# A change to a kernel

A Trainium2 kernel in Tile. Each change is traced through the code before it is run; then its result is given, and at the end why.

## The inputs

From the reference program:

~~~python
D_MODEL = 1024
BATCH = 1
SEQ = 256
DEPTH = 1
DEC_BATCH = 1
DEC_SEQ = 512
PAST_LEN = 128
MIX_WIDTH = D_MODEL
ATTN_WIDTH = MIX_WIDTH // 2
HEAD_DIM = 64
N_HEADS = ATTN_WIDTH // HEAD_DIM
N_KV_HEADS = 2
KV_GROUP = N_HEADS // N_KV_HEADS
KV_WIDTH = N_KV_HEADS * HEAD_DIM
WINDOW = 128
ATTN_BLOCK = 128
HG_WIDTH = MIX_WIDTH - ATTN_WIDTH
HG_EXPAND = 128
HG_HEADS = HG_WIDTH // HG_EXPAND
HG_DK = HG_EXPAND
HG_DV = HG_WIDTH // HG_HEADS
HG_KDIM = HG_HEADS * HG_DK
HG_CHUNK = 64
D_FF = 2816
ALPHA = (2.0 * DEPTH) ** 0.25
BETA_INIT = (8.0 * DEPTH) ** -0.25
EPS = 1e-5
IN_SIZES = (ATTN_WIDTH, KV_WIDTH, KV_WIDTH, HG_KDIM, HG_KDIM, HG_KDIM, HG_WIDTH, HG_WIDTH)
IN_COLS = ATTN_WIDTH + 2 * KV_WIDTH + 3 * HG_KDIM + 2 * HG_WIDTH
kernel_name = "hymba_swa_hgrn2_macaron_deepnorm_encoder"
_drawn_inputs = setup_inputs
def setup_inputs(seed: int = 0) -> dict:
    key = jax.random.key(seed)
    ks = jax.random.split(key, 16)
    f32 = jnp.float32
    nrm = lambda k, shp, s: jax.random.normal(k, shp, f32) * s
    x_prompt = jax.random.normal(ks[0], (BATCH, SEQ, D_MODEL), f32)
    x_sample = jax.random.normal(ks[1], (DEC_BATCH, DEC_SEQ, D_MODEL), f32)
    ln_g = 1.0 + nrm(ks[2], (DEPTH, 3, D_MODEL), 0.02)
    ln_b = nrm(ks[3], (DEPTH, 3, D_MODEL), 0.02)
    ffn_w13 = nrm(ks[4], (DEPTH, 2, D_MODEL, 2 * D_FF), D_MODEL ** -0.5)
    ffn_w2 = nrm(ks[5], (DEPTH, 2, D_FF, D_MODEL), BETA_INIT * D_FF ** -0.5)
    col_scale = jnp.concatenate([
        jnp.ones((ATTN_WIDTH + KV_WIDTH,), f32),
        jnp.full((KV_WIDTH,), BETA_INIT, f32),
        jnp.ones((3 * HG_KDIM,), f32),
        jnp.full((HG_WIDTH,), BETA_INIT, f32),
        jnp.ones((HG_WIDTH,), f32)])
    w_in = nrm(ks[6], (DEPTH, D_MODEL, IN_COLS), D_MODEL ** -0.5) * col_scale
    attn_sink = nrm(ks[7], (DEPTH, N_HEADS), 0.5)
    attn_norm_g = 1.0 + nrm(ks[8], (DEPTH, ATTN_WIDTH), 0.02)
    hg_lb_fwd = nrm(ks[9], (DEPTH + 1, HG_KDIM), 0.5)
    hg_lb_bwd = nrm(ks[10], (DEPTH + 1, HG_KDIM), 0.5)
    hg_norm_g = 1.0 + nrm(ks[11], (DEPTH, HG_WIDTH), 0.02)
    w_out = nrm(ks[12], (DEPTH, MIX_WIDTH, D_MODEL), BETA_INIT * MIX_WIDTH ** -0.5)
    return {"x_prompt": x_prompt, "x_sample": x_sample, "ln_g": ln_g, "ln_b": ln_b,
            "ffn_w13": ffn_w13, "ffn_w2": ffn_w2, "w_in": w_in, "attn_sink": attn_sink,
            "attn_norm_g": attn_norm_g, "hg_lb_fwd": hg_lb_fwd, "hg_lb_bwd": hg_lb_bwd,
            "hg_norm_g": hg_norm_g, "w_out": w_out}
def setup_inputs(seed=0):
    import zlib
    import numpy as np
    out = dict(_drawn_inputs(seed))
    spreads = {}
    factors = {'attn_sink': 8.0, 'attn_norm_g': 8.0, 'hg_norm_g': 8.0}
    for name, (base, spread) in spreads.items():
        noise = np.random.default_rng([zlib.crc32(name.encode()), seed]).standard_normal(out[name].shape)
        drawn = base * np.exp(spread * noise) if base else spread * noise
        out[name] = __import__('jax').numpy.asarray(drawn.astype(out[name].dtype))
    for name, factor in factors.items():
        out[name] = (out[name] * factor).astype(out[name].dtype)
    return out
~~~

## The kernel

This version passes the check below. Parts that the changes do not touch are left out, as marked.

~~~python
from contextlib import ExitStack
import concourse.bass as bass
import concourse.tile as tile
from concourse import mybir
from concourse._compat import with_exitstack
F32 = mybir.dt.float32
F32R = mybir.dt.float32r
U8 = mybir.dt.uint8
AF = mybir.ActivationFunctionType
ALU = mybir.AluOpType
PSUM = bass.MemoryType.PSUM
P = 128
D = 1024
KT = D // P
D_FF = 2816
NF = D_FF // P
TS = 512
TP = 256
T = TS + TP
NT = T // P
NH = 8
HH = 4
ALPHA = 2.0 ** 0.25
EPS = 1e-5
Q = 32
LEVELS = [1, 2, 4, 8, 16]
SEQ_OF = [(0, 3)] * 4 + [(4, 5)] * 2
def view(t, off, dims):
    return bass.AP(t.tensor, t.offset + off, [list(t.ap[0])] + [list(d) for d in dims])
@with_exitstack
def encoder_layer(ctx: ExitStack, tc: tile.TileContext, a, y_prompt, y_sample):
    nc = tc.nc
    pe, act, dve, pool = nc.tensor, nc.scalar, nc.vector, nc.gpsimd
    cst = ctx.enter_context(tc.tile_pool(name="cst", bufs=1))
    wp = ctx.enter_context(tc.tile_pool(name="wp", bufs=1))
    bp = ctx.enter_context(tc.tile_pool(name="bp", bufs=1))
    st = ctx.enter_context(tc.tile_pool(name="st", bufs=2))
    psA = ctx.enter_context(tc.tile_pool(name="psA", bufs=4, space=PSUM))
    psD = ctx.enter_context(tc.tile_pool(name="psD", bufs=2, space=PSUM))
    psT = ctx.enter_context(tc.tile_pool(name="psT", bufs=1, space=PSUM))
    dram = ctx.enter_context(tc.tile_pool(name="dram", bufs=1, space=bass.MemoryType.DRAM))
# ... lines 42 to 45 left out
    xr = cst.tile([P, NT, D], F32, name="xr")
    ident = cst.tile([P, P], F32, name="ident")
    park = dram.tile([NT, P, D], F32, name="park")
    areaA = cst.tile([P, 3 * 4096], F32R, name="areaA")
    B = {}
    def area_b(n, dt):
        size = 3 * 2048 if n == 1 else 3 * 1024
        B[n] = cst.tile([P, size], dt, name=f"areaB{n}", tag=f"areaB{n}")
    BUFS = {"Kt": (1536, 2), "Ut": (1536, 2), "kc": (1024, 2), "Xt": (1152, 1), "P2": (1024, 1),
            "Dt": (768, 1), "P1": (768, 1), "Ft": (1536, 1), "qt": (768, 1), "nr": (384, 1), "Dc": (192, 1),
            "xb": (1536, 2)}
    def buf(tag, dt=F32, n=None):
        size, count = BUFS[tag]
        t_ = bp.tile([P, size], dt, name=tag, tag=tag, bufs=count)
        return t_ if n is None else t_[:, :n]
    def halves(tag, dt=F32):
        return buf(tag, dt).rearrange("p (a b) -> p a b", a=2)
    def xT(t, hl, k, n=1):
        return view(areaA, (t % 3) * 4096 + (t // 3) * 2048 + hl * 1024 + k * P, [[1, n * P]])
    def tri(off, n=P):
        return view(areaA, off, [[4096, 3], [1, n]])
    def spot(b):
        return (areaA, b * 1024, 4096) if b < 4 else (B[1], (b - 4) * 1024, 2048) if b < 6 else (B[2], 0, 1024)
    mhalf = cst.tile([P, 6], F32, name="mhalf")
    dve.memset(mhalf, -0.5)
    def psd(name):
        return psD.tile([P, 512], F32, name=name, tag="pd")
    def pst(name, which):
        return psT.tile([P, 512], F32, name=name, tag=f"pt{which}")
    def psa(name):
        return psA.tile([P, 512], F32, name=name, tag="pa")
    def split(dst_hi, dst_lo, src):
        act.copy(dst_hi, src)
        dve.tensor_tensor(dst_lo, src, dst_hi.bitcast(F32), ALU.subtract)
    def ring():
        return wp.tile([P, 1024], F32R, name="ring", tag="ring", bufs=6)
    def raw_tile():
        return wp.tile([P, 1024], F32, name="raw", tag="raw", bufs=4)
    def load(*srcs):
        raw = raw_tile()
        if len(srcs[0].shape) == 2:
            nc.sync.dma_start(raw, srcs[0])
            return raw
        r3 = raw.rearrange("p (k c) -> p k c", k=srcs[0].shape[1])
        c0 = 0
        for s in srcs:
            nc.sync.dma_start(r3[:, :, c0:c0 + s.shape[2]], s)
            c0 += s.shape[2]
        return raw
    def unit(*srcs, hl=None):
        raw = load(*srcs)
        hl = hl or (ring(), ring())
        split(hl[0], hl[1], raw)
        return hl
    def col_unit(w, c0, n=P, k0=0, kn=KT):
        return w[k0 * P:(k0 + kn) * P, c0:c0 + n].rearrange("(k p) c -> p k c", p=P)
    PASSES = ((0, 0), (0, 1), (1, 0))
    CHUNK = 8
    def proj_fm_n(hls, pos):
        pos += [[] for _ in hls]
        for g in range(2):
            for hl, po in zip(hls, pos):
                pt = psa("pa")[:, :384]
                po.append(pt)
                n = 0
                for k in range(KT):
                    for wi, xi in PASSES:
                        pe.matmul(pt, lhsT=hl[wi][:, k * P:(k + 1) * P], rhs=tri(g * 2048 + xi * 1024 + k * P),
                                  start=n == 0, stop=n == 3 * KT - 1)
                        n += 1
                        if n % CHUNK == 0:
                            yield
    def run(gen):
        for _ in gen:
            pass
    def proj_fm(hl):
        pos = []
        run(proj_fm_n([hl], pos))
        return pos[0]
    def each(dst, pos, op):
        for g in range(2):
            op(dst[:, g * 384:(g + 1) * 384], pos[g])
    def turned(src, hi, lo, which):
        pt = pst("ptr", which) if which < 2 else psd("ptr")
        for k in range(4):
            pe.transpose(pt[:, k * P:(k + 1) * P], src[:, k * P:(k + 1) * P], ident)
        split(hi, lo, pt)
    def transposed(t):
        for half in range(2):
            turned(xr[:, t, half * 512:half * 512 + 512], xT(t, 0, half * 4, 4), xT(t, 1, half * 4, 4), half)
        act.mul(xr[:, t, :], xr[:, t, :], ALPHA)
    def constants():
        k = {}
        rows = raw_tile()[:24, :P]
        nc.sync.dma_start(rows[0:4, :], a["attn_norm_g"][0].rearrange("(j p) -> j p", p=P))
        nc.sync.dma_start(rows[4:8, :], a["hg_norm_g"][0].rearrange("(j p) -> j p", p=P))
        nc.sync.dma_start(rows[8:16, :], a["hg_lb_fwd"].rearrange("l (j p) -> (l j) p", p=P))
        nc.sync.dma_start(rows[16:24, :], a["hg_lb_bwd"].rearrange("l (j p) -> (l j) p", p=P))
        pc = pst("pc", 0)
        pe.transpose(pc[:, :24], rows, ident[:24, :24])
        colc = cst.tile([P, 24], F32, name="colc")
        act.copy(colc, pc[:, :24])
        lbr = colc[:, 8:24].rearrange("p (d l j) -> p d l j", d=2, l=2)
        lbm = cst.tile([P, 2, HH], F32, name="lbm")
        dve.tensor_tensor(lbm, lbr[:, :, 0, :], lbr[:, :, 1, :], ALU.max)
        lbe = cst.tile([P, 2, 2, HH], F32, name="lbe")
        for l in range(2):
            dve.tensor_tensor(lbe[:, l], lbr[:, :, l, :], lbm, ALU.subtract)
        act.activation(lbe, lbe, AF.Exp)
        lbs = cst.tile([P, 2, HH], F32, name="lbs")
        dve.tensor_tensor(lbs, lbe[:, 0], lbe[:, 1], ALU.add)
        dve.reciprocal(lbs, lbs)
        lb = cst.tile([P, 2, HH], F32, name="lb")
        dve.tensor_tensor(lb, lbe[:, 0], lbs, ALU.mult)
        oml = cst.tile([P, 2, HH], F32, name="oml")
        dve.tensor_scalar(oml, lb, -1.0, 1.0, ALU.mult, ALU.add)
        noml = cst.tile([P, 2, HH], F32, name="noml")
        dve.tensor_scalar(noml, oml, -1.0, None, ALU.mult)
        sink = cst.tile([P, NH], F32, name="sink")
        sk = a["attn_sink"][0]
        nc.sync.dma_start(sink, bass.AP(sk.tensor, sk.offset, [[0, P], [1, NH]]))
        masks = cst.tile([P, len(LEVELS), Q], U8, name="masks")
        mraw = raw_tile()
        nc.sync.dma_start(mraw[:, :len(LEVELS) * Q], a["c_masks"])
        dve.tensor_copy(masks.rearrange("p l c -> p (l c)"), mraw[:, :len(LEVELS) * Q])
        qsc = cst.tile([P, 4], F32, name="qsc")
        nc.sync.dma_start(qsc, a["c_qscale"])
        k.update(colc=colc, lb=lb, oml=oml, noml=noml, sink=sink, masks=masks, qsc=qsc)
        return k
    B11, B21, T2, T1, T3, B22, T4 = range(7)
    def blk(b, i):
        tl, off, dist = spot(b)
        return [view(tl, i * dist + off + hl * 512, [[1, 512]]) for hl in range(2)]
    def form(b, src, i, which):
        turned(src, *blk(b, i), which)
    def form_base(b, i, which):
        n, m = {B11: (0, 0), B21: (0, 512), T4: (3, 0), B22: (3, 512)}[b]
        form(b, xr[:, i + n, m:m + 512], i, which)
    def form_sums():
        pieces = [t_[:, n * 512:(n + 1) * 512] for t_ in (buf("Kt"), buf("Kt")) for n in range(3)]
        def parts(i):
            x, y = xr[:, i, :], xr[:, i + 3, :]
            return pieces[2 * i], pieces[2 * i + 1], x[:, :512], x[:, 512:], y[:, :512], y[:, 512:]
        def t2(i):
            u, v, b11, b21, b12, b22 = parts(i)
            dve.tensor_tensor(u, b12, b11, ALU.subtract)
            dve.tensor_tensor(v, b22, u, ALU.subtract)
            form(T2, v, i, 2)
        def t1(i):
            u, v, b11, b21, b12, b22 = parts(i)
            form(T1, u, i, 0)
            pool.tensor_tensor(v, b21, v, ALU.subtract)
        def t3(i):
            u, v, b11, b21, b12, b22 = parts(i)
            dve.tensor_tensor(u, b22, b12, ALU.subtract)
            form(T3, u, i, 2)
        def t4(i):
            form(T4, parts(i)[1], i, 2)
        return [lambda f=f: [f(i) for i in range(3)] for f in (t2, t1, t3, t4)]
    def scale_residual(t):
        act.mul(xr[:, t, :], xr[:, t, :], ALPHA)
    def ln_sums():
        return st.tile([P, 16], F32, name="ln")
    def ln_stats(t, w, junk=None):
        x = [xr[:, t, c * 512:(c + 1) * 512] for c in range(2)]
        nm, ve, rs = [w[:, 13 + n:14 + n] for n in range(3)]
        if junk:
            dve.tensor_scalar(nm, w[:, 0:1], w[:, 1:2], -1.0 / D, ALU.add, ALU.mult)
            for c in range(2):
                act.activation(junk[c], x[c], AF.Square, bias=nm, accum_out=w[:, 2 + c:3 + c])
            pool.tensor_scalar(ve, w[:, 2:3], w[:, 3:4], 1.0 / D, ALU.add, ALU.mult)
            pool.tensor_scalar(ve, ve, EPS, None, ALU.add)
        else:
            bs = w[:, :12].rearrange("p (a b) -> p a b", a=2)
            for c in range(2):
                dve.bn_stats(bs[:, c, :], x[c])
            dve.bn_aggr(w[:, 13:15], bs)
            dve.tensor_scalar(ve, ve, EPS, None, ALU.add)
            dve.tensor_scalar(nm, nm, -1.0, None, ALU.mult)
        pool.tensor_tensor(rs, ve, mhalf[:, 0:1], ALU.pow)
        return nm, rs
    def ln_apply(t, stats, rows, n=D):
        for s_, r_, o0, o1 in ((stats[0], rows[0], ALU.add, ALU.mult), (stats[1], rows[1], ALU.mult, ALU.add)):
            for c in range(0, D, n):
                x = xr[:, t, c:c + n]
                dve.scalar_tensor_tensor(x, x, s_, r_[:, c:c + n], o0, o1)
    def ln_rows(i, place):
        out = []
        for n in "gb":
            t_ = place()
            row = a["ln_" + n][0, i, :]
            nc.sync.dma_start(t_, bass.AP(row.tensor, row.offset, [[0, P], [1, D]]))
            out.append(t_)
        return out
    def pair_view(raw):
        return raw.rearrange("p (m k c) -> p m k c", m=2, k=4)
    def pair_loads(idx, j):
        out = []
        for n in range(2):
            raw = raw_tile()
            nc.sync.dma_start(raw, a["w13_t"][idx, j, n].rearrange("p m k c -> p (m k c)"))
            out.append(pair_view(raw))
        return out
    def pair_weights(r, slots=()):
        A11, A21, A12, A22 = r[0][:, 0], r[0][:, 1], r[1][:, 0], r[1][:, 1]
        slots = list(slots)
        out = []
        S = {}
        def put(src):
            rg = (slots.pop(0) if slots else None) or ring()
            v = rg.rearrange("p (s k c) -> p s k c", s=2, k=4)
            split(v[:, 0], v[:, 1], src)
            out.append(v)
        def diff(n, x, y, op=ALU.subtract):
            if n < 4:
                t_ = buf(("Dt", "P1", "Ft")[n - 1], n=512)
                S[n] = t_.rearrange("p (k c) -> p k c", k=4)
            else:
                S[n] = S[2]
            dve.tensor_tensor(S[n], x, y, op)
        def s2():
            diff(1, A21, A22, ALU.add)
            diff(2, S[1], A11)
            put(S[2])
        def s3():
            diff(3, A11, A21)
            put(S[3])
        def s4():
            diff(4, A12, S[2])
            put(S[4])
        return [lambda: put(A11), lambda: put(A12), s2, lambda: put(S[1]), s3, s4, lambda: put(A22)], out
    def pair_products(ws, C, fill, par):
        Ab, Cb, Bb = psa("pa")[:, :384], psa("pa")[:, :384], pst("pb", par)[:, :384]
        s1, us = buf("nr"), buf("qt")
        u2, s5 = us[:, :384], us[:, 384:]
        C11, C12, C22 = C
        def product(b, bank, more=False):
            n = 0
            tl, off, dist = spot(b)
            for k in range(4):
                for wi, xi in PASSES:
                    pe.matmul(bank, lhsT=ws[b][:, wi, k, :],
                              rhs=view(tl, off + xi * 512 + k * P, [[dist, 3], [1, P]]),
                              start=n == 0 and not more, stop=n == 11, skip_group_check=True)
                    n += 1
            fill(b)
        product(B11, Ab)
        act.copy(s1, Ab)
        product(B21, Cb)
        dve.tensor_tensor(C11, s1, Cb, ALU.add)
        product(T2, Ab, True)
        act.copy(u2, Ab)
        product(T1, Bb)
        act.copy(s5, Bb)
        product(T3, Ab, True)
        dve.tensor_tensor(C22, s5, Ab, ALU.add)
        product(B22, Bb, True)
        dve.tensor_tensor(C12, u2, Bb, ALU.add)
        product(T4, Ab, True)
        return Ab
    CONST = {}
    W2R = ("kc", "kc", "P2", "Xt")
    ORD = (1, 2, 0, 2, 1, 0, 2, 0, 2, 0, 2)
    def ffn(idx, ln_idx, tail, first):
        w2 = a["ffn_w2"][0, idx]
        hT = {}
        def gate_pair(ws, fill):
            G = halves("Ut")
            C21 = pair_products(ws, [G[:, 0, :384], G[:, 0, 384:], G[:, 1, 384:]], fill, 0)
            act.activation(G[:, 0, :], G[:, 0, :], AF.Silu)
            act.activation(G[:, 1, 384:], G[:, 1, 384:], AF.Silu)
            act.activation(G[:, 1, :384], C21, AF.Silu)
            return G
        def up_pair(ws, G, hs, fill):
            H = halves("Ut")
            C21 = pair_products(ws, [H[:, 0, :384], H[:, 0, 384:], H[:, 1, 384:]], fill, 1)
            dve.tensor_tensor(H[:, 0, :], H[:, 0, :], G[:, 0, :], ALU.mult)
            dve.tensor_tensor(H[:, 1, 384:], H[:, 1, 384:], G[:, 1, 384:], ALU.mult)
            dve.tensor_tensor(H[:, 1, :384], G[:, 1, :384], C21, ALU.mult)
            for j in range(2):
                split(hs[j][:, :T], hs[j][:, T:], H[:, j, :])
        def w2_units(s, last=False):
            raws = [load(w2[f * P:(f + 1) * P, :]) for f in (2 * s, 2 * s + 1)]
            out = [[], []]
            for c in range(2):
                for j in range(2):
                    rg = buf(W2R[c * 2 + j], F32R, 1024) if not last else \
                        view(B[2], c * 1024, [[1, 1024]]) if j else view(B[1], 3072 + c * 1024, [[1, 1024]])
                    split(rg[:, :512], rg[:, 512:], raws[j][:, c * 512:(c + 1) * 512])
                    out[c].append((rg[:, :512], rg[:, 512:]))
            return out
        def group(fs, hl, t, c, total=None):
            pd = psd("pd")
            n, tot = 0, 3 * len(fs)
            for f, w in zip(fs, hl):
                for hi, wi in PASSES:
                    pe.matmul(pd, lhsT=hT[f][:, hi * T + t * P:hi * T + (t + 1) * P], rhs=w[wi],
                              start=n == 0, stop=n == tot - 1)
                    n += 1
            xs = xr[:, t, c * 512:(c + 1) * 512]
            dve.scalar_tensor_tensor(xs, pd, 0.5, xs, ALU.mult, ALU.add, accum_out=total)
        NS = NF // 2
        def weights(n):
            do, out = pair_weights(pair_loads(idx, (n % 2) * NS + n // 2))
            for f in do:
                f()
            return out
        def first_pairs(start):
            G = halves("Ut")
            hl = []
            def plain(n, blocks):
                for m in range(2):
                    bank = psa("pa")[:, :384]
                    i = 0
                    for (hi, lo), b in zip(hl, blocks):
                        tl, off, dist = spot(b)
                        for k in range(4):
                            for w, xi in ((hi, 0), (hi, 1), (lo, 0)):
                                pe.matmul(bank, lhsT=w[:, m, k, :],
                                          rhs=view(tl, off + xi * 512 + k * P, [[dist, 3], [1, P]]),
                                          start=i == 0, stop=i == 23)
                                i += 1
                    act.activation(G[:, m, n * 384:(n + 1) * 384], bank, AF.Silu)
            r = pair_loads(idx, 0)
            ru = pair_loads(idx, NS)
            for b, raw in zip((B11, B21), r):
                start(b)
                hl.append([pair_view(ring()) for _ in range(2)])
                split(*hl[-1], raw)
            do, ws = pair_weights(ru, [None, None] + [buf(n, F32R, 1024) for n in W2R])
            plain(0, (B11, B21))
            for b in (T4, B22):
                start(b)
            plain(1, (T4, B22))
            sums = form_sums()
            for f in (do[0], do[1], sums[0], do[2], sums[1], do[3], sums[2], do[4], do[5], sums[3], do[6]):
                f()
            return G, ws
        G, ws = first(idx, NS) if idx == 0 else first_pairs(first)
        w2l = {}
        for s in range(NS):
            if s > 0:
                w2l[s - 1] = w2_units(s - 1)
                wg, ws = ws, weights(2 * s + 1)
            todo = [(c, t) for c in range(2) for t in range(NT)] if 0 < s < NS - 1 else []
            def fill(n, s=s, todo=todo):
                if todo and n >= 0:
                    c, t = todo.pop(0)
                    group([2 * s - 2, 2 * s - 1], w2l[s - 1][c], t, c)
            if s > 0:
                G = gate_pair(wg, lambda n: fill(n - 2))
            if s < NS - 1:
                hs = [buf("Kt", F32R) for _ in range(2)]
            else:
                hs = [view(B[1], j * 2 * T, [[1, 2 * T]]) for j in range(2)]
            hT[2 * s], hT[2 * s + 1] = hs
            wu, ws = ws, (weights(2 * s + 2) if s < NS - 1 else None)
            if s == 1 and not CONST:
                CONST.update(constants())
            up_pair(wu, G, hs, fill)
            if s == 0:
                for t in range(NT):
                    scale_residual(t)
        hl = [w2l[NS - 2], w2_units(NS - 1, True)]
        bc = ln_rows(ln_idx, raw_tile)
        stats = {}
        def finish(t):
            ln_apply(t, stats[t], bc, 512 if t == NT - 1 else D)
            tail(t)
        for t in range(NT):
            w = ln_sums()
            last = t == NT - 1
            for c in range(2):
                group(range(NF - 4, NF), hl[0][c] + hl[1][c], t, c, None if last else w[:, c:c + 1])
            stats[t] = ln_stats(t, w, None if last else [buf("Ft", n=512)] * 2)
            if t > 0:
                finish(t - 1)
        finish(NT - 1)
    def first_a(idx, ns):
        area_b(1, F32R)
        area_b(2, F32R)
        rw = [raw_tile() for _ in range(2)]
        xb = [buf("Kt") for _ in range(2)] + [buf("xb") for _ in range(2)]
        xb = [t_.rearrange("p (k c) -> p k c", k=4) for t_ in xb]
        PLACE = (B11, B21, T4, B22)
        STEPS = ([(0, 1), (1, 2), (2, 4)], [(0, 2), (2, 4)], [(0, 2), (2, 4)], [(0, 2), (2, 4)])
        for q in range(4):
            for k0, k1 in STEPS[q]:
                if q < 2:
                    nc.sync.dma_start(pair_view(rw[q])[:, :, k0:k1], a["w13_t"][idx, 0, q][:, :, k0:k1])
                nc.sync.dma_start(xb[q][:, k0:k1], a["x_t"][q // 2, q % 2][:, k0:k1])
        ru = pair_loads(idx, ns)
        nc.sync.dma_start(ident, a["c_ident"])
        for t in range(NT):
            nc.sync.dma_start(xr[:, t, :], x_rows[t])
        def piece(b, hl, k0, k1):
            tl, off, dist = spot(b)
            return view(tl, off + hl * 512 + k0 * P, [[P, k1 - k0], [dist, 3], [1, P]])
        def put(b, src, k0, k1):
            split(piece(b, 0, k0, k1), piece(b, 1, k0, k1),
                  src[:, k0:k1].rearrange("p k (i c) -> p k i c", i=3))
        G = halves("Ut")
        wq = [[pair_view(ring()) for _ in range(2)] for _ in range(2)]
        do, ws = pair_weights(ru, [None, None] + [buf(n, F32R, 1024) for n in W2R])
        for n in range(2):
            banks = [psa("pa")[:, :384] for _ in range(2)]
            for q in (2 * n, 2 * n + 1):
                b = PLACE[q]
                tl, off, dist = spot(b)
                hi, lo = wq[q % 2]
                for k0, k1 in STEPS[q]:
                    if n == 0:
                        split(hi[:, :, k0:k1], lo[:, :, k0:k1], pair_view(rw[q])[:, :, k0:k1])
                    put(b, xb[q], k0, k1)
                    for k in range(k0, k1):
                        for m in range(2):
                            for i, (w, xi) in enumerate(((hi, 0), (hi, 1), (lo, 0))):
                                pe.matmul(banks[m], lhsT=w[:, m, k, :],
                                          rhs=view(tl, off + xi * 512 + k * P, [[dist, 3], [1, P]]),
                                          start=q % 2 == 0 and k == 0 and i == 0,
                                          stop=q % 2 == 1 and k == 3 and i == 2)
            if n:
                do[0]()
                do[1]()
            for m in range(2):
                act.activation(G[:, m, n * 384:(n + 1) * 384], banks[m], AF.Silu)
        b11, b21, b12, b22 = xb
        def sums(b, src):
            for k0 in (0, 2):
                put(b, src, k0, k0 + 2)
        dve.tensor_tensor(b11, b12, b11, ALU.subtract)
        dve.tensor_tensor(b12, b22, b12, ALU.subtract)
        dve.tensor_tensor(b22, b22, b11, ALU.subtract)
        pool.tensor_tensor(b21, b21, b22, ALU.subtract)
        sums(T2, b22)
        do[2]()
        do[3]()
        sums(T1, b11)
        do[4]()
        sums(T3, b12)
        do[5]()
        do[6]()
        sums(T4, b21)
        return G, ws
    def tail_mix(t):
        transposed(t)
        nc.sync.dma_start(park[t], xr[:, t, :])
    ffn(0, 0, tail_mix, first_a)
    w_in = a["w_in"][0]
    w_out = a["w_out"][0]
    QO, KO, VO, QH, FF, FB, IH, GH = 0, 512, 640, 768, 1280, 1792, 2304, 2816
    TILES = ((0, 4), (4, 2))
# ... lines 498 to 508 left out
    ORDER = ["f0", "b0", "q0", "k", "a0", "a1", "a2", "a3", "v", "i00", "i01", "i10", "i11", "f1", "b1", "q1",
             "f2", "b2", "q2", "f3", "b3", "q3", "g00", "g01", "g10", "g11"]
    units = {}
    def take(name, ahead=2):
        for n in ORDER[:ORDER.index(name) + 1 + ahead]:
            if n not in units:
                units[n] = unit(*srcs[n])
        return units[name]
    colc, lb, oml, noml, sink, masks, qsc = [CONST[n] for n in
                                             ("colc", "lb", "oml", "noml", "sink", "masks", "qsc")]
    ssq = cst.tile([P, HH, NT], F32, name="ssq")
    orr = cst.tile([P, HH, NT], F32, name="orr")
# ... lines 521 to 534 left out
    def hgrn_gates(h, pf, pb, state):
        Ft = halves("Ft")
        Kt = halves("Kt")
        state["F"], state["K"] = Ft, Kt
        for d, p_ in ((1, pf), (0, pb)):
            s = Kt[:, 1 - d, :]
            li = 1 - d
            each(s, p_, lambda d, p: act.activation(d, p, AF.Sigmoid))
            dve.tensor_scalar(Ft[:, d, :], s, oml[:, li, h:h + 1], lb[:, li, h:h + 1], ALU.mult, ALU.add)
            dve.tensor_scalar(s, s, 1.0, noml[:, li, h:h + 1], ALU.subtract, ALU.mult)
    def hgrn_scores(h, pq, state):
        Ft, Kt = state["F"], state["K"]
        Ut = halves("Ut")
        Xt = buf("Xt")
        qt = buf("qt")
        ks = buf("kc", n=T)
        each(qt, pq, act.copy)
        dve.tensor_tensor(Ut, view(qt, 0, [[0, 2], [1, T]]), Ft, ALU.mult)
        dve.tensor_tensor(ks, Kt[:, 0, :], Kt[:, 1, :], ALU.add)
        Dt, P1 = [buf(n).rearrange("p (t c) -> p t c", t=NT) for n in ("Dt", "P1")]
        P2 = buf("P2").rearrange("p (a b) -> p a b", a=4)
        state["A"] = Dt, P1, P2
        Dc = buf("Dc").rearrange("p (t c) -> p t c", t=NT)
        pb = psd("pdg")
        def quads(pb, key, query, w=Q):
            for t in range(NT):
                for j in range(P // w):
                    pe.matmul(pb[j * w:(j + 1) * w, t * w:(t + 1) * w], lhsT=key(t, j), rhs=query(t, j),
                              start=True, stop=True)
        def at(tile_, side, t, c, w=Q):
            return view(tile_, side * T + t * P + c * w, [[1, w]])
        quads(pb, lambda t, j: at(ks, 0, t, j), lambda t, j: at(qt, 0, t, j))
        act.copy(Dc.rearrange("p t c -> p (t c)"), pb[:, :NT * Q])
        tot, off = Ft, 0
        for li, lvl in enumerate(LEVELS + [32, 64, 128, 256]):
            nb = T // lvl
            if lvl < Q:
                kc = buf("kc")
                act.copy(view(kc, 0, [[2 * lvl, nb // 2], [lvl, 2], [1, lvl]]),
                         view(Kt, 0, [[2 * lvl, nb // 2], [T + lvl, 2], [1, lvl]]))
                pb = psd("plv")
                quads(pb, lambda t, j: at(kc, 0, t, j), lambda t, j: view(
                    Ut, t * P + j * Q, [[2 * lvl, 16 // lvl], [T + lvl, 2], [1, lvl]]))
                dve.copy_predicated(Dc, view(masks, li * Q, [[0, NT], [1, Q]]),
# ... lines 579 to 631 left out
        Dt, P1, P2 = state["A"]
# ... lines 633 to 650 left out
    def values(c):
        return proj_tm(f"i{c}", lambda t, p: act.copy(xr[:, t, c * 256:(c + 1) * 256], p))
    hs = [{} for _ in range(HH)]
    def hgrn_head(h):
        pos = []
        if h == 0:
            yield from proj_fm_n([take("f0", 1), take("b0")], pos)
        else:
            yield from proj_fm_n([take(f"f{h}")], pos)
            yield from proj_fm_n([take(f"b{h}")], pos2 := [])
            pos += pos2
        hgrn_gates(h, *pos, hs[h])
        yield from proj_fm_n([take(f"q{h}")], pq := [])
        yield from hgrn_scores(h, pq[0], hs[h])
# ... lines 665 to 667 left out
    if True:
        negrel = buf("nr")
        nc.sync.dma_start(negrel, a["c_negrel"])
        QT = [halves(n, F32R) for n in ("Kt", "Ut", "Kt", "Ut")]
        KK = [[view(B[2], (2 * n + hl) * T, [[1, T]]) for hl in range(2)] for n in range(2)]
        Ls = [view(B[1], j * 1536, [[384, 4], [1, 384]]) for j in range(2)]
        V = view(B[1], 4 * T, [[P, NT], [1, P]])
# ... lines 675 to 702 left out
        def attend(t, kv):
# ... lines 704 to 709 left out
            mx = st.tile([P, 4], F32, name="mx")
            nm = st.tile([P, 4], F32, name="nm")
            es = st.tile([P, 4], F32, name="es")
            den = st.tile([P, 4], F32, name="den")
            L = Ls[kv]
            pp = {}
            def logits(j):
                h = h0 + j
                ps = psd("ps")
                for hl in range(2):
                    pe.matmul(ps[:, :nk * P], lhsT=QT[j][:, kv, t * P:(t + 1) * P],
                              rhs=KK[kv][hl][:, kb0 * P:(kb1 + 1) * P], start=hl == 0, stop=hl == 1)
                dve.tensor_tensor_reduce(
                    out=L[:, j, :nk * P], in0=ps[:, :nk * P], in1=negrel[:, ro:ro + nk * P],
                    scale=2.0 ** -(h + 1), scalar=sink[:, h:h + 1], op0=ALU.add, op1=ALU.max,
                    accum_out=mx[:, j:j + 1])
            def turn(j):
                pp[j] = pst("pp", j % 2)
                for i in range(nk):
                    pe.transpose(pp[j][:, i * P:(i + 1) * P], L[:, j, i * P:(i + 1) * P], ident)
                (dve.tensor_copy if j % 2 else act.copy)(PTs[j % 2][:, :nk * P], pp[j][:, :nk * P])
            def outputs(j):
                h = h0 + j
                for i in range(nk):
                    pe.matmul(pp[j][:, 384:448], lhsT=PTs[j % 2][:, i * P:(i + 1) * P],
                              rhs=V[:, kb0 + i, kv * 64:kv * 64 + 64], start=i == 0, stop=i == nk - 1)
                act.mul(o[:, h * 64:(h + 1) * 64], pp[j][:, 384:448], den[:, j:j + 1])
# ... lines 737 to 757 left out
            if kv:
                ss = st.tile([P, 1], F32, name="ss")
                act.activation(L[:, 0:2, :256], o.rearrange("p (a b) -> p a b", a=2), AF.Square, accum_out=ss)
                sv = st.tile([P, 1], F32, name="sv")
                dve.tensor_scalar(sv, ss, 1.0 / 512, EPS, ALU.mult, ALU.add)
                rs = st.tile([P, 1], F32, name="ars")
                pool.tensor_tensor(rs, sv, mhalf[:, 0:1], ALU.pow)
                dve.tensor_scalar(o, o, rs, None, ALU.mult)
        def background():
            yield from values(0)
            hgrn_out(0, hs[0])
            yield
            yield from values(1)
            yield from hgrn_head(1)
            hgrn_out(1, hs[1])
        back = background()
        def step(gen):
            return next(gen, back) is not back
# ... lines 776 to 783 left out
        run(back)
    def cat_in(hi, lo, src, g):
        act.mul(hi, src, g)
        dve.scalar_tensor_tensor(lo, src, g, hi.bitcast(F32), ALU.mult, ALU.subtract)
    area_b(1, F32R)
    area_b(2, F32)
    catA, gates_ = B[1], B[2]
    def cat(t, hl, k):
        if k >= 4:
            return xT(t, hl, k)
        return view(catA, (t % 3) * 2048 + (t // 3) * 1024 + hl * 512 + k * P, [[1, P]])
    def gate(t, c0, n):
        return view(gates_, (t % 3) * 1024 + (t // 3) * 512 + c0, [[1, n]])
# ... lines 797 to 804 left out
    def gates(c):
        def evac(t, p):
            sg = buf("kc", n=256)
            act.activation(sg, p, AF.Sigmoid)
            dve.tensor_tensor(gate(t, c * 256, 256), sg, p, ALU.mult)
        return proj_tm(f"g{c}", evac)
# ... lines 811 to 813 left out
    def out_unit(k, *places):
        raw = load(w_out[k * P:(k + 1) * P, :])
        if not isinstance(places[0], list):
            split(places[0], places[1], raw)
            return [[p_[:, c * 512:(c + 1) * 512] for c in range(2)] for p_ in places]
        for c in range(2):
            split(places[0][c], places[1][c], raw[:, c * 512:(c + 1) * 512])
        return places
    wo = [out_unit(k, ring(), ring()) for k in range(3)]
    spare = [[], []]
    for k in (3, 4):
        big = [buf(n, F32R) for n in ("Ut", "Kt")]
        wo.append(out_unit(k, *[p_[:, :1024] for p_ in big]))
        for n in range(2):
            spare[n].append(big[n][:, 1024:])
    wo.append(out_unit(5, *spare))
    wo.append(out_unit(6, *[buf(n, F32R, 1024) for n in ("Xt", "P2")]))
    area_b(2, F32R)
    wo.append(out_unit(7, [view(B[2], 2048 + c * 512, [[1, 512]]) for c in range(2)],
                       [buf(n, F32R, 512) for n in ("Dt", "P1")]))
    def out_part(t, po, ks):
        for c in range(2):
            for k in ks:
                for n, (xi, wi) in enumerate(PASSES):
                    pe.matmul(po[c], lhsT=cat(t, xi, k), rhs=wo[k][wi][c],
                              start=k == 0 and n == 0, stop=k == KT - 1 and n == 2)
# ... lines 840 to 844 left out
    for h in range(HH):
        og = buf("qt").rearrange("p (t c) -> p t c", t=NT)
        for t in range(NT):
            dve.scalar_tensor_tensor(og[:, t, :], xr[:, t, h * P:(h + 1) * P], orr[:, h, t:t + 1],
                                     gate(t, h * P, P), ALU.mult, ALU.mult)
        for n in range(2):
            pt = pst("pch", n)
            for i in range(3):
                pe.transpose(pt[:, i * P:(i + 1) * P], og[:, 3 * n + i, :], ident)
            hi, lo = [tri(n * 2048 + hl * 1024 + (4 + h) * P) for hl in range(2)]
            cat_in(hi, lo, pt[:, :384].rearrange("p (t c) -> p t c", t=3), colc[:, 4 + h:5 + h])
    for t in order:
        nc.sync.dma_start(xr[:, t, :], park[t])
    bc = ln_rows(1, lambda: buf("kc"))
    stats = {}
    def finish(t):
        ln_apply(t, stats[t], bc)
        if t < 3:
            form_base(B11, t, 0)
            form_base(B21, t, 1)
        else:
            form_base(T4, t - 3, 0)
    for t in order:
        if t not in pos:
# ... lines 869 to 873 left out
        for c in range(2):
            xs = xr[:, t, c * 512:(c + 1) * 512]
            dve.scalar_tensor_tensor(xs, pos[t][c], 1.0, xs, ALU.mult, ALU.add,
                                     accum_out=None if last else w[:, c:c + 1])
        stats[t] = ln_stats(t, w, None if last else pos[t])
        if t > 0:
            finish(t - 1)
    finish(NT - 1)
    area_b(1, F32R)
    def start_b(b):
        if b == B22:
            for i in range(3):
                form_base(b, i, (1, 2, 1)[i])
    def tail_out(t):
        n = 512 if t == NT - 1 else D
        for c in range(0, D, n):
            nc.sync.dma_start(y_rows[t][:, c:c + n], xr[:, t, c:c + n])
    ffn(1, 2, tail_out, start_b)
_INS = ["x_prompt", "x_sample", "ln_g", "ln_b", "ffn_w13", "ffn_w2", "w_in", "attn_sink",
        "attn_norm_g", "hg_lb_fwd", "hg_lb_bwd", "hg_norm_g", "w_out"]
def _constants():
# ... lines 895 to 901 left out
    for n, h in enumerate(LEVELS):
        m[:, n, :] = (i[:, None] % Q // (2 * h) == j // (2 * h)) & (i[:, None] % Q // h != j // h)
    c["c_masks"] = m.reshape(P, -1)
    head = np.arange(4)[None, :] + 4 * (i[:, None] >= 64)
    c["c_qscale"] = (2.0 ** (head + 1) / 8.0).astype(np.float32)
    return c
def _layouts(arrays):
    import numpy as np
    x = np.concatenate([arrays["x_sample"][0], arrays["x_prompt"][0]], axis=0)
    xt = x.reshape(2, T // 2, 2, 4, P).transpose(0, 2, 4, 3, 1)
    w = arrays["ffn_w13"][0].reshape(2, 2, 4, P, NF, 2, P).transpose(0, 4, 1, 3, 5, 2, 6)
    return {"x_t": np.ascontiguousarray(xt), "w13_t": np.ascontiguousarray(w)}
def kernel(**inputs):
    import numpy as np
    import concourse.bacc as bacc
    from concourse.bass_utils import run_bass_kernel_spmd
    nc = bacc.Bacc("TRN2", target_bir_lowering=False, num_devices=1, dynamic_dma_scratch_size=2048)
    arrays = {n: np.ascontiguousarray(inputs[n]) for n in _INS}
    arrays.update(_layouts(arrays))
    del arrays["ffn_w13"]
    arrays.update(_constants())
    aps = {n: nc.dram_tensor(n, v.shape, mybir.dt.from_np(v.dtype), kind="ExternalInput").ap()
           for n, v in arrays.items()}
    y_p = nc.dram_tensor("y_prompt", (1, TP, D), F32, kind="ExternalOutput").ap()
    y_s = nc.dram_tensor("y_sample", (1, TS, D), F32, kind="ExternalOutput").ap()
    with tile.TileContext(nc) as tc:
        encoder_layer(tc, aps, y_p, y_s)
    r = run_bass_kernel_spmd(nc, [arrays], core_ids=[0])
    return r.results[0]["y_prompt"], r.results[0]["y_sample"]
~~~

## The check

Each version is built for the chip and then run in the instruction-level simulator with its race detector on. The run must end, and the outputs must be finite and agree with the reference within bounds. A version can fail by a data race, a semaphore race, a deadlock, NaN or inf, wrong values, a read of memory that it has not written, or a refusal by the build. The simulator fills memory that was never written with NaN and refuses most reads of bytes that still belong to an earlier tile. Tile gives a tile its slot at its first write; tiles of one tag take their slots in the order in which the code first writes them, while other ready work may be reordered; a deadlock over slots is found when the kernel is built. The race detector takes semaphore waits and drains, with what follows from them, as order. Queue order serves between TensorE's matmuls and transposes, except in the row-tile case below; on another engine it does not order a compute instruction's write after an earlier compute instruction's read, whatever the distance. It also counts as data races, when nothing orders them, two engines on one PSUM bank and 32-partition quadrant, reads included; two matmuls from different row tiles of one tiling mode into one bank and quadrant; and two Pool instructions in which different Q7 cores both read or both write the same 16 partitions, the cores being counted from each operand's start partition. A wait on an engine's compute instruction covers its earlier compute instructions. Most reads of SBUF or PSUM bytes last written under another tensor's name are refused, padding included.

## Change 1, to the kernel above

~~~diff
--- before.py
+++ after.py
@@ -125,7 +125,10 @@
     def each(dst, pos, op):
         for g in range(2):
             op(dst[:, g * 384:(g + 1) * 384], pos[g])
-    def turned(src, hi, lo, which):
+    def split_neg(dst_hi, dst_lo, src):
+        act.mul(dst_hi, src, -1.0)
+        dve.scalar_tensor_tensor(dst_lo, src, -1.0, dst_hi.bitcast(F32), ALU.mult, ALU.subtract)
+    def turned(src, hi, lo, which, split=split):
         pt = pst("ptr", which) if which < 2 else psd("ptr")
         for k in range(4):
             pe.transpose(pt[:, k * P:(k + 1) * P], src[:, k * P:(k + 1) * P], ident)
@@ -176,8 +179,8 @@
     def blk(b, i):
         tl, off, dist = spot(b)
         return [view(tl, i * dist + off + hl * 512, [[1, 512]]) for hl in range(2)]
-    def form(b, src, i, which):
-        turned(src, *blk(b, i), which)
+    def form(b, src, i, which, split=split):
+        turned(src, *blk(b, i), which, split)
     def form_base(b, i, which):
         n, m = {B11: (0, 0), B21: (0, 512), T4: (3, 0), B22: (3, 512)}[b]
         form(b, xr[:, i + n, m:m + 512], i, which)
@@ -188,19 +191,19 @@
             return pieces[2 * i], pieces[2 * i + 1], x[:, :512], x[:, 512:], y[:, :512], y[:, 512:]
         def t2(i):
             u, v, b11, b21, b12, b22 = parts(i)
-            dve.tensor_tensor(u, b12, b11, ALU.subtract)
-            dve.tensor_tensor(v, b22, u, ALU.subtract)
+            dve.tensor_tensor(u, b11, b12, ALU.subtract)
+            dve.scalar_tensor_tensor(v, u, -1.0, b22, ALU.mult, ALU.subtract)
             form(T2, v, i, 2)
         def t1(i):
             u, v, b11, b21, b12, b22 = parts(i)
             form(T1, u, i, 0)
-            pool.tensor_tensor(v, b21, v, ALU.subtract)
+            pool.tensor_tensor(v, b21, v, ALU.add)
         def t3(i):
             u, v, b11, b21, b12, b22 = parts(i)
             dve.tensor_tensor(u, b22, b12, ALU.subtract)
             form(T3, u, i, 2)
         def t4(i):
-            form(T4, parts(i)[1], i, 2)
+            form(T4, parts(i)[1], i, 2, split_neg)
         return [lambda f=f: [f(i) for i in range(3)] for f in (t2, t1, t3, t4)]
     def scale_residual(t):
         act.mul(xr[:, t, :], xr[:, t, :], ALPHA)
@@ -237,17 +240,17 @@
             nc.sync.dma_start(t_, bass.AP(row.tensor, row.offset, [[0, P], [1, D]]))
             out.append(t_)
         return out
-    def pair_view(raw):
-        return raw.rearrange("p (m k c) -> p m k c", m=2, k=4)
     def pair_loads(idx, j):
-        out = []
-        for n in range(2):
-            raw = raw_tile()
-            nc.sync.dma_start(raw, a["w13_t"][idx, j, n].rearrange("p m k c -> p (m k c)"))
-            out.append(pair_view(raw))
-        return out
+        w = a["w13_t"][idx, j]
+        base = buf("xb").rearrange("p (b k c) -> p b k c", b=3, k=4)
+        nc.sync.dma_start(base, w[:, :3])
+        sums = raw_tile().rearrange("p (b k c) -> p b k c", b=2, k=4)
+        nc.sync.dma_start(sums, w[:, :2])
+        for b in range(2):
+            nc.gpsimd.dma_start(sums[:, b], w[:, 3], accum_op=ALU.add)
+        return [base[:, b] for b in range(3)] + [sums[:, b] for b in range(2)]
     def pair_weights(r, slots=()):
-        A11, A21, A12, A22 = r[0][:, 0], r[0][:, 1], r[1][:, 0], r[1][:, 1]
+        A22, A11, A12, S1, S3 = r
         slots = list(slots)
         out = []
         S = {}
@@ -256,24 +259,16 @@
             v = rg.rearrange("p (s k c) -> p s k c", s=2, k=4)
             split(v[:, 0], v[:, 1], src)
             out.append(v)
-        def diff(n, x, y, op=ALU.subtract):
-            if n < 4:
-                t_ = buf(("Dt", "P1", "Ft")[n - 1], n=512)
-                S[n] = t_.rearrange("p (k c) -> p k c", k=4)
-            else:
-                S[n] = S[2]
-            dve.tensor_tensor(S[n], x, y, op)
+        def add(tag, x, y):
+            t_ = buf(tag, n=512).rearrange("p (k c) -> p k c", k=4)
+            dve.tensor_tensor(t_, x, y, ALU.add)
+            return t_
         def s2():
-            diff(1, A21, A22, ALU.add)
-            diff(2, S[1], A11)
+            S[2] = add("Dt", S1, A11)
             put(S[2])
-        def s3():
-            diff(3, A11, A21)
-            put(S[3])
         def s4():
-            diff(4, A12, S[2])
-            put(S[4])
-        return [lambda: put(A11), lambda: put(A12), s2, lambda: put(S[1]), s3, s4, lambda: put(A22)], out
+            put(add("P1", S[2], A12))
+        return [lambda: put(A11), lambda: put(A12), s2, lambda: put(S1), lambda: put(S3), s4, lambda: put(A22)], out
     def pair_products(ws, C, fill, par):
         Ab, Cb, Bb = psa("pa")[:, :384], psa("pa")[:, :384], pst("pb", par)[:, :384]
         s1, us = buf("nr"), buf("qt")
@@ -304,6 +299,7 @@
         product(T4, Ab, True)
         return Ab
     CONST = {}
+    BLOCK = ((1, 2), (3, 0))
     W2R = ("kc", "kc", "P2", "Xt")
     ORD = (1, 2, 0, 2, 1, 0, 2, 0, 2, 0, 2)
     def ffn(idx, ln_idx, tail, first):
@@ -313,15 +309,15 @@
             G = halves("Ut")
             C21 = pair_products(ws, [G[:, 0, :384], G[:, 0, 384:], G[:, 1, 384:]], fill, 0)
             act.activation(G[:, 0, :], G[:, 0, :], AF.Silu)
-            act.activation(G[:, 1, 384:], G[:, 1, 384:], AF.Silu)
-            act.activation(G[:, 1, :384], C21, AF.Silu)
+            act.activation(G[:, 1, 384:], G[:, 1, 384:], AF.Silu, scale=-1.0)
+            act.activation(G[:, 1, :384], C21, AF.Silu, scale=-1.0)
             return G
         def up_pair(ws, G, hs, fill):
             H = halves("Ut")
             C21 = pair_products(ws, [H[:, 0, :384], H[:, 0, 384:], H[:, 1, 384:]], fill, 1)
             dve.tensor_tensor(H[:, 0, :], H[:, 0, :], G[:, 0, :], ALU.mult)
-            dve.tensor_tensor(H[:, 1, 384:], H[:, 1, 384:], G[:, 1, 384:], ALU.mult)
-            dve.tensor_tensor(H[:, 1, :384], G[:, 1, :384], C21, ALU.mult)
+            dve.scalar_tensor_tensor(H[:, 1, 384:], H[:, 1, 384:], -1.0, G[:, 1, 384:], ALU.mult, ALU.mult)
+            dve.scalar_tensor_tensor(H[:, 1, :384], C21, -1.0, G[:, 1, :384], ALU.mult, ALU.mult)
             for j in range(2):
                 split(hs[j][:, :T], hs[j][:, T:], H[:, j, :])
         def w2_units(s, last=False):
@@ -366,11 +362,14 @@
                                           start=i == 0, stop=i == 23)
                                 i += 1
                     act.activation(G[:, m, n * 384:(n + 1) * 384], bank, AF.Silu)
-            r = pair_loads(idx, 0)
+            r = [raw_tile().rearrange("p (m k c) -> p m k c", m=2, k=4) for _ in range(2)]
+            for n in range(2):
+                for m in range(2):
+                    nc.sync.dma_start(r[n][:, m], a["w13_t"][idx, 0][:, BLOCK[m][n]])
             ru = pair_loads(idx, NS)
             for b, raw in zip((B11, B21), r):
                 start(b)
-                hl.append([pair_view(ring()) for _ in range(2)])
+                hl.append([ring().rearrange("p (m k c) -> p m k c", m=2, k=4) for _ in range(2)])
                 split(*hl[-1], raw)
             do, ws = pair_weights(ru, [None, None] + [buf(n, F32R, 1024) for n in W2R])
             plain(0, (B11, B21))
@@ -424,15 +423,17 @@
     def first_a(idx, ns):
         area_b(1, F32R)
         area_b(2, F32R)
-        rw = [raw_tile() for _ in range(2)]
-        xb = [buf("Kt") for _ in range(2)] + [buf("xb") for _ in range(2)]
+        rw = [raw_tile().rearrange("p (m k c) -> p m k c", m=2, k=4) for _ in range(2)]
+        G = halves("Ut")
+        xb = [buf(n) for n in ("Kt", "Kt", "Ft", "Ut")]
         xb = [t_.rearrange("p (k c) -> p k c", k=4) for t_ in xb]
         PLACE = (B11, B21, T4, B22)
         STEPS = ([(0, 1), (1, 2), (2, 4)], [(0, 2), (2, 4)], [(0, 2), (2, 4)], [(0, 2), (2, 4)])
         for q in range(4):
             for k0, k1 in STEPS[q]:
                 if q < 2:
-                    nc.sync.dma_start(pair_view(rw[q])[:, :, k0:k1], a["w13_t"][idx, 0, q][:, :, k0:k1])
+                    for m in range(2):
+                        nc.sync.dma_start(rw[q][:, m, k0:k1], a["w13_t"][idx, 0][:, BLOCK[m][q], k0:k1])
                 nc.sync.dma_start(xb[q][:, k0:k1], a["x_t"][q // 2, q % 2][:, k0:k1])
         ru = pair_loads(idx, ns)
         nc.sync.dma_start(ident, a["c_ident"])
@@ -441,11 +442,10 @@
         def piece(b, hl, k0, k1):
             tl, off, dist = spot(b)
             return view(tl, off + hl * 512 + k0 * P, [[P, k1 - k0], [dist, 3], [1, P]])
-        def put(b, src, k0, k1):
+        def put(b, src, k0, k1, split=split):
             split(piece(b, 0, k0, k1), piece(b, 1, k0, k1),
                   src[:, k0:k1].rearrange("p k (i c) -> p k i c", i=3))
-        G = halves("Ut")
-        wq = [[pair_view(ring()) for _ in range(2)] for _ in range(2)]
+        wq = [[ring().rearrange("p (m k c) -> p m k c", m=2, k=4) for _ in range(2)] for _ in range(2)]
         do, ws = pair_weights(ru, [None, None] + [buf(n, F32R, 1024) for n in W2R])
         for n in range(2):
             banks = [psa("pa")[:, :384] for _ in range(2)]
@@ -455,7 +455,7 @@
                 hi, lo = wq[q % 2]
                 for k0, k1 in STEPS[q]:
                     if n == 0:
-                        split(hi[:, :, k0:k1], lo[:, :, k0:k1], pair_view(rw[q])[:, :, k0:k1])
+                        split(hi[:, :, k0:k1], lo[:, :, k0:k1], rw[q][:, :, k0:k1])
                     put(b, xb[q], k0, k1)
                     for k in range(k0, k1):
                         for m in range(2):
@@ -470,13 +470,13 @@
             for m in range(2):
                 act.activation(G[:, m, n * 384:(n + 1) * 384], banks[m], AF.Silu)
         b11, b21, b12, b22 = xb
-        def sums(b, src):
+        def sums(b, src, split=split):
             for k0 in (0, 2):
-                put(b, src, k0, k0 + 2)
-        dve.tensor_tensor(b11, b12, b11, ALU.subtract)
+                put(b, src, k0, k0 + 2, split)
+        dve.tensor_tensor(b11, b11, b12, ALU.subtract)
         dve.tensor_tensor(b12, b22, b12, ALU.subtract)
-        dve.tensor_tensor(b22, b22, b11, ALU.subtract)
-        pool.tensor_tensor(b21, b21, b22, ALU.subtract)
+        dve.scalar_tensor_tensor(b22, b11, -1.0, b22, ALU.mult, ALU.subtract)
+        pool.tensor_tensor(b21, b21, b22, ALU.add)
         sums(T2, b22)
         do[2]()
         do[3]()
@@ -485,7 +485,7 @@
         sums(T3, b12)
         do[5]()
         do[6]()
-        sums(T4, b21)
+        sums(T4, b21, split_neg)
         return G, ws
     def tail_mix(t):
         transposed(t)
@@ -909,7 +909,8 @@
     import numpy as np
     x = np.concatenate([arrays["x_sample"][0], arrays["x_prompt"][0]], axis=0)
     xt = x.reshape(2, T // 2, 2, 4, P).transpose(0, 2, 4, 3, 1)
-    w = arrays["ffn_w13"][0].reshape(2, 2, 4, P, NF, 2, P).transpose(0, 4, 1, 3, 5, 2, 6)
+    w = arrays["ffn_w13"][0].reshape(2, 2, 4, P, NF, 2, P).transpose(0, 4, 3, 5, 1, 2, 6)
+    w = w.reshape(2, NF, P, 4, 4, P)[:, :, :, [3, 0, 1, 2]]
     return {"x_t": np.ascontiguousarray(xt), "w13_t": np.ascontiguousarray(w)}
 def kernel(**inputs):
     import numpy as np
~~~

### Trace

1. The diff, in order.
- `split_neg` is added: `act.mul` by -1, then a DVE `scalar_tensor_tensor`. `turned` and `form` take a split function.
- `form_sums`: the signs of T2, T1 and T4 change.
- `pair_loads`: one `xb` tile (1536) for three blocks and one raw tile for two sums, completed by two accumulating Pool DMAs.
- `pair_weights`: only Dt and P1 are used, with additions.
- `BLOCK` is added.
- `gate_pair` and `up_pair` negate the second row.
- `first_pairs` and `first_a`: weights come by block, x goes to Kt, Kt, Ft, Ut, and the sums change sign.
- `_layouts`: `w13_t` becomes [2, 22, 128, 4, 4, 128].

2. Layout. The reshape gives axes (idx, n, k, p, j, m, c). Transpose `(0, 4, 3, 5, 1, 2, 6)` gives (idx, j, p, m, n, k, c), so the flat block is 2m+n: 0 = A11, 1 = A12, 2 = A21, 3 = A22. After `[3, 0, 1, 2]` the order is A22, A11, A12, A21. `BLOCK = ((1, 2), (3, 0))` gives A11, A12 for m=0 and A21, A22 for m=1. `a["w13_t"][idx, 0][:, BLOCK[m][q], k0:k1]` is then weight (m, n=q), as the old `[idx, 0, q]` was. In `pair_loads`, base is A22, A11, A12. Sums start as A22, A11 and both gain A21. `A22, A11, A12, S1, S3 = r` matches that list.

3. Are the signs consistent? Before: S1 = A21+A22, S2 = S1-A11, S3 = A11-A21, S4 = A12-S2. Negating A21 and A22 in that scheme gives -(A21+A22), -(S1+A11), A11+A21 and A12+S1+A11. The new weights are S1, S1+A11, A11+A21 and S2+A12, so S1, S2 and A22 carry a minus to be moved to the x side. `t2` gives u = b11-b12 = -T1 and v = -u-b22 = -T2. `t1` forms -T1 and leaves v = b21-T2 = T4. `t3` is unchanged. `t4` stores -T4 through `split_neg`. Each of the seven products equals the product of the scheme with row m=1 negated.

4. Outputs of that row. G[:, 1, :384] is C21 and G[:, 1, 384:] is C22; both Silu calls have `scale=-1.0`. In `up_pair` both halves are multiplied by -1 and by G. The gate of pair 0 comes from plain products of unnegated weights, so its G is true, and `up_pair` negates only the up side. C11 and C12 need no sign. The signs close.

5. `first_a` by hand: b11 := b11-b12 = -T1; b12 := b22-b12 = T3; b22 := -b11-b22 = T1-B22 = -T2; b21 := B21-T2 = T4. `sums(T4, b21, split_neg)` stores -T4. The in-place order is sound, since b12 is read for b11 before being overwritten, and b22 is read for b12 before its own overwrite. The `put` calls of q=0..3 read xb before these writes; the tile dependencies order them.

6. Does an accumulate meet a DMA still in flight? The base write `dma_start(sums, w[:, :2])` goes from the sync queue, the accumulates from Pool. The Trainium skill (DMA page) says an accumulate reads its destination and writes it later, and that queues give no order, only the completion semaphore does. Here both DMAs touch one tile, so Tile's write-after-write dependency makes Pool wait for the sync DMA. The two accumulates use `sums[:, 0]` and `sums[:, 1]`, 512 elements each, disjoint. No destination element is named twice, source and destination are F32, and the issuer is GpSimd, the engine the page requires. `put(S1)` and `add("Dt", S1, A11)` depend on the accumulates. The bytes accumulated onto were all written by the base DMA (2 x 512 of 1024). The scratch of 2048 is small, but each DMA is 128 rows of 2 KiB, about nine descriptors on the write side per engine. That closes.

7. Slots. xb has two buffers: in `first_a` only `ru` takes one, since x moved out. Raw: rw 0, rw 1, one sums tile, of four. Ut: G is called first but first written at the Silu of n=0; xb[3] is written earlier by DMA. Both fit two slots. `H` in the first `up_pair` needs the slot of b22, whose last readers (`sums(T2, b22)` and the Pool add) come earlier in the code. Ft holds b12 until `sums(T3, b12)`; Ft next serves `ln_stats`. Kt goes to `hs` as earlier. No pool grows.

8. Could the steady loop wedge? At trip s=1 the order is w2 raws (2), xb/raw of weights(3), `gate_pair`, then xb/raw of weights(4), and in the first `ffn` the two raws of `constants`; a middle trip is the same without `constants`, and the last omits the second. Pair n's xb waits for pair n-2's `put(A22)`. The ring order is the unchanged seven puts on six slots, with raw use per pair down from two to one. Dt of the next pair waits for `add("P1", S[2], A12)`; P1 waits for the put of S4. Each wait points at an earlier tile of the same order, and the Pool DMAs wait on their own sums write. No cycle is found.

9. Operands. `split_neg` from `turned` reads one PSUM tensor plus SBUF, legal, and `cat_in` has that form. From `put` the patterns are `[[P, 2], [1024, 3], [1, 128]]`: three free dims on a `scalar_tensor_tensor` carrying an immediate. The tensor_tensor in `split` takes the same three dims. Is that legal here? The Trainium skill states that the layout with three 3-D patterns has no immediates, and says nothing of this instruction's layout. The dims cannot merge in that order. This stays an open risk rather than a shown fault. The other new operations have at most two free dims.

10. Engine neighbours. In `form_sums`, Pool adds into v while T2's transposes read v; Tile orders that write after the read, and `t4` reads after it. `act.mul` writes F32R hi before DVE reads it bitcast. PSUM tiles are those of `turned`, one bank each, with ACT and DVE serialized as in `split`.

11. Weighing. The algebra, layout, slots and DMA order close on the lines. The riskiest new access is the accumulating Pool DMA into `sums`, closed by the same-tile dependency on its base write. The three-dim `scalar_tensor_tensor` of `sums(T4, b21, split_neg)` is the residual doubt, as a build refusal. The forecast is a pass.

Verdict before the run: it passes the check (chance of passing: 64 in 100).

### Result

The version was refused by the build.

~~~text
AssertionError: scalar_tensor_tensor: in1 lowers to [[3072, 128], [128, 2], [1024, 3], [1, 128]], which has 3 free dimensions of more than one element; the compiler back end takes at most two besides the partition dimension (contiguous dimensions merge: slice or rearrange the operand so that they do, or issue one scalar_tensor_tensor per outer index) (the compiler back end: "ScalarTensorTensor instruction requires 2D or 3D inputs")
  line 488, in first_a: sums(T4, b21, split_neg)
  line 475, in sums: put(b, src, k0, k0 + 2, split)
  line 446, in put: split(piece(b, 0, k0, k1), piece(b, 1, k0, k1),
  line 130, in split_neg: dve.scalar_tensor_tensor(dst_lo, src, -1.0, dst_hi.bitcast(F32), ALU.mult, ALU.subtract)
~~~

## Trying a fix

Step 9 of the trace found it. The message's in1 is `dst_hi`: [128, 2] is the `k0, k0 + 2` pair, [1024, 3] the token groups and [1, 128] the row. `sums(T4, b21, split_neg)` must pass one k per call, leaving two.

~~~diff
--- before.py
+++ after.py
@@ -471,7 +471,7 @@
                 act.activation(G[:, m, n * 384:(n + 1) * 384], banks[m], AF.Silu)
         b11, b21, b12, b22 = xb
-        def sums(b, src, split=split):
-            for k0 in (0, 2):
-                put(b, src, k0, k0 + 2, split)
+        def sums(b, src, split=split, step=2):
+            for k0 in range(0, 4, step):
+                put(b, src, k0, k0 + step, split)
         dve.tensor_tensor(b11, b11, b12, ALU.subtract)
         dve.tensor_tensor(b12, b22, b12, ALU.subtract)
@@ -486,5 +486,5 @@
         do[5]()
         do[6]()
-        sums(T4, b21, split_neg)
+        sums(T4, b21, split_neg, 1)
         return G, ws
     def tail_mix(t):
~~~

Each T4 call now has free dimensions 1, 3 and 128, so two hold more than one element; `STEPS` already slices a single k. The four calls write the same bytes as the two before, and no tile is added. The other `split_neg` calls get contiguous rows. What the refusal may have hidden is a later fault, above all around the accumulating Pool DMAs and their slots; the signs and waits recounted in the trace hold, so a pass is likelier. Chance of passing: 80 in 100.

The patched version passed the check.

The run confirms that the three-dimension operand was what the build refused, and that the accumulating Pool DMAs, slots and signs pass the check; the patched version was not run on a chip. The patch cures the fault for the check. It keeps every part of the change and gives up only the two-k calls for T4, four `put` calls in place of two.

## Why change 1 failed

The deciding rule comes from the message: a `scalar_tensor_tensor` operand may have at most two free dimensions of more than one element besides the partition, after contiguous ones merge. In `piece` the dimension over the three token groups stands between the k dimension and the row, so nothing merges.

Before the change these views went only through plain `split`, whose `act.copy` and `dve.tensor_tensor` accepted them.

On a chip. The build refuses this version, so no program exists and nothing reaches a chip.

The trace in hindsight. Step 9 reached the operand, noted that its dimensions do not merge, and left "an open risk rather than a shown fault". Step 11 forecast a pass over that open question. The comparison with `split` could not close it, because `split` uses `dve.tensor_tensor`, a different instruction.

The printed code gave a hint, though not the limit. `cat_in` gives `scalar_tensor_tensor` a view with two free dimensions, `[[4096, 3], [1, n]]`, while `put` hands over three. The skill's statement about immediates concerns the layout with three 3-D patterns; the limit that decides here comes from the message.

Step 9 also says that the other new operations have at most two free dims. The new `act.mul(dst_hi, src, -1.0)` in the same call wrote the three-dimensional `piece`, though the message does not object to that one. Steps 2, 3 and 5, on the layout and the signs, hold, and the patched version passed with them unchanged.

To carry over. When a change swaps `tensor_tensor` for `scalar_tensor_tensor` in a helper, count the free dimensions of every operand at each call site after contiguous ones merge; three that were accepted before are refused for the new instruction.
